# A change to a kernel

A Trainium2 kernel in raw Bass. Each change is traced through the code before it is run; then its result is given, and at the end why.

## The inputs

From the reference program:

~~~python
D_MODEL = 2048
BATCH = 1
SEQ = 256
DEPTH = 1
DEC_BATCH = 8
DEC_SEQ = 1
PAST_LEN = 2048
PAGE_SIZE = 128
HEAD_DIM = 128
HEADS_PER_GROUP = 4
ATT_GROUPS = ((128, 1), (512, 4), (2048, 16))
N_ATT_GROUPS = len(ATT_GROUPS)
N_ATT_HEADS = N_ATT_GROUPS * HEADS_PER_GROUP
ATT_WIDTH = N_ATT_HEADS * HEAD_DIM
ATT_OUT_WIDTH = HEADS_PER_GROUP * HEAD_DIM
ATT_SCALE = HEAD_DIM ** -0.5
ROPE_THETA = 10000.0
QBLOCK = 128
SSM_WIDTH = D_MODEL // 2
SSM_GROUP = 16
SSM_GROUPS = SSM_WIDTH // SSM_GROUP
SSM_STATE = 64
D_FF = ((8 * D_MODEL // 3 + 127) // 128) * 128
IN_WIDTH = 3 * ATT_WIDTH + SSM_WIDTH + 2 * D_MODEL
RMS_EPS = 1e-6
kernel_name = "dilated_attn_s5_gated_macaron_step"
~~~

The reference program's inputs, by name, type and shape:

~~~text
x_prompt: float32 [1, 256, 2048]
x_sample: float32 [8, 1, 2048]
cache_kv_w128: float32 [1, 8, 2, 128, 4, 128]
cache_kv_w512: float32 [1, 8, 2, 512, 4, 128]
cache_kv_w2048: float32 [1, 8, 2, 2048, 4, 128]
state_ssm_re: float32 [1, 8, 64, 64]
state_ssm_im: float32 [1, 8, 64, 64]
ffn1_norm: float32 [1, 2048]
ffn1_w_gate: float32 [1, 2048, 5504]
ffn1_w_up: float32 [1, 2048, 5504]
ffn1_w_down: float32 [1, 5504, 2048]
mix_norm: float32 [1, 2048]
w_in: float32 [1, 2048, 9728]
q_norm: float32 [1, 12, 128]
k_norm: float32 [1, 12, 128]
ssm_lambda_re: float32 [1, 64, 64]
ssm_lambda_im: float32 [1, 64, 64]
ssm_log_dt: float32 [1, 64]
ssm_b_re: float32 [1, 64, 64, 16]
ssm_b_im: float32 [1, 64, 64, 16]
ssm_c_re: float32 [1, 64, 16, 64]
ssm_c_im: float32 [1, 64, 16, 64]
ssm_d: float32 [1, 1024]
glu_w: float32 [1, 1024, 1024]
glu_b: float32 [1, 1024]
w_attn_branch: float32 [1, 512, 2048]
w_ssm_branch: float32 [1, 1024, 2048]
w_out: float32 [1, 2048, 2048]
ffn2_norm: float32 [1, 2048]
ffn2_w_gate: float32 [1, 2048, 5504]
ffn2_w_up: float32 [1, 2048, 5504]
ffn2_w_down: float32 [1, 5504, 2048]
~~~

## The kernel

This version passes the check below. Parts that the changes do not touch are left out, as marked.

~~~python
import numpy as np
import concourse.bass as bass
from concourse import mybir
D = 2048
P = 128
KD = D // P
NT = 256
NS = 8
T = NT + NS
FF = 5504
HD = 128
NSLOT = 4
GROUPS = ((128, 1), (512, 4), (2048, 16))
NG = len(GROUPS)
NH = NG * NSLOT
# ... lines 16 to 22 left out
UOFF = 3 * NH * HD
# ... lines 24 to 45 left out
V_NORM, V_HEAD, V_GLU, NV = (0, 16, 32), 48, 72, 80
# ... lines 47 to 107 left out
def build_layer(nc, A, O):
# ... lines 109 to 118 left out
    def tile(name, shape, dt=f32, at=None):
        if at is None:
            at = region(4 * int(np.prod(shape[1:])))
        return nc.alloc_sbuf_tensor_at(name, shape, dt, offset=at)
# ... lines 123 to 133 left out
    rstd = tile("rstd", [P, T])
    sd = tile("sd", [P, T])
    ident, mean_w, head_w, ones = (tile(n, [P, P]) for n in ("ident", "mean_w", "head_w", "ones"))
    vec = tile("vec", [P, NV])
    small = tile("small", [P, 4])
    eps_t, halfpi_t = small[:, 0:1], small[:, 1:2]
    RX = region(CH)
    x_t = tile("x_t", [P, KD, T], f32, RX)
    u4, att_v, qb1 = tiles(RX, CH, ("u4", [P, NTILE, NS + NB + NS]),
                           ("att_v", [P, NSLOT, T]),
                           ("qb1", [P, NSLOT * HD]))
    RG = region(2 * CH)
    xg_hi, xg_lo = tiles(RG, 2 * CH, ("xg_hi", [P, KD, T], f32r), ("xg_lo", [P, KD, T], f32r))
    s_hi, s_lo, zs_v = tiles(RG, 2 * CH, ("s_hi", [P, SC, T], f32r), ("s_lo", [P, SC, T], f32r), ("zs_v", [P, SC, T]))
    y_rows = tile("y_rows", [P, 3, D], f32, RG)
    RA = region(2 * CH)
    act_hi, act_lo = tiles(RA, 2 * CH, ("act_hi", [P, KD, T], f32r), ("act_lo", [P, KD, T], f32r))
    x_rows = tile("x_rows", [P, 3, D], f32, RA)
    gates = tile("gates", [P, 2 * KD, T], f32, RA)
    masks, probs, probs_t, dec_p, dec_diag = tiles(
        RA + CH, CH, ("masks", [P, NG * (P + NT)]), ("probs", [P, NG * (P + NT)]),
        ("probs_t", [P, 9, P]), ("dec_p", [NS * NSLOT, NG * P + NG]), ("dec_diag", [NS * NSLOT, NG, NS * NSLOT]))
    RT = region(5 * 8 * T)
    gate_v, up_v, silu_v, hid_v, sq_v = tiles(RT, 40 * T, *((n, [P, 2, T]) for n in ("gate_v", "up_v", "silu_v", "hid_v", "sq_v")))
    prod = [tile(f"prod{k}", [P, NSLOT, HD], f32, RT + 8 * T * (k + 1)) for k in range(2)]
    sv = tile("sv", [P, 2, 4 * NB], f32, RT + 24 * T)
    squares_v = [sq_v, hid_v]
    att_hi, att_lo = tiles(RT + 8 * T, 32 * T, ("att_hi", [P, NSLOT, T], f32r), ("att_lo", [P, NSLOT, T], f32r))
    RQ = region(8 * T)
# ... lines 163 to 169 stand in the diff
                      ("v_tok", [P, 2, NH * HD]))
    tab0, tab1, z_out, d_tmp, z_in, xs, p_tmp = tiles(
        RM, QKV, ("tab0", [P, TB]), ("tab1", [P, TB]), ("z_out", [P, 2, 4 * NB]), ("d_tmp", [P, 2, 4 * NB]), ("z_in", [P, 2, 4 * NB]),
        ("xs", [P, 2, 4, NS + 1 + NB]), ("p_tmp", [P, 2, 4 * NB]))
    tab = [tab0, tab1]
    zs_hi, zs_lo, yt_v = tiles(RM, QKV, ("zs_hi", [P, SC, T], f32r), ("zs_lo", [P, SC, T], f32r), ("yt_v", [P, SC, T]))
    RR = region(4 * (SC * T + 2 * T + 2 * 512 + 512))
    RRN = top[0] - RR
    u_t, cs, k_rows, s_rows = tiles(RR, RRN, ("u_t", [P, SC, T]), ("cs", [P, 2, T]), ("k_rows", [P, 2, 512]), ("s_rows", [P, 512]))
    ku = [tile(f"ku{k}", [P, NSLOT * HD], f32, RR + 2048 * k) for k in range(4)]
    vu = [tile(f"vu{k}", [P, NSLOT * HD], f32, RR + 2048 * k) for k in range(6)]
    xnew, xtmp, st_rows = tiles(RR, RRN, ("xnew", [P, 2, 256]), ("xtmp", [P, 3, 256]), ("st_rows", [P, 6, P]))
    em_tab, ctmp, b_in, c_in = tiles(RM, top[0] - RM, ("em_tab", [P, 3, NTILE, NB]),
                                           ("ctmp", [P, 2, NTILE, NB // 2]), ("b_in", [P, 2, NTILE, 16]),
                                           ("c_in", [P, 2, SC, 64]))
    prm, pw, npowi, wf, scr = tiles(RM + 40960, top[0] - RM - 40960, ("prm", [P, 4 * NTILE]), ("pw", [P, 2, NTILE, LAGS]),
                                   ("npowi", [P, NTILE, LAGS]), ("wf", [P, 2, NTILE, STEP]), ("scr", [P, 26, NTILE]))
    vec_rows, prm_rows, log_dt, x0_rows = tiles(RM, 4096, ("vec_rows", [P, P]), ("prm_rows", [P, P]), ("log_dt", [P, 2]),
                                                ("x0_rows", [P, 2, 2, P]))
    BASE2 = 4 * (2 * NTILE * NB + NTILE * NB + 2 * NTILE * NB // 2)
    pre, bb_t, ca5, kbig, ca_tmp, im_tmp, c_exp, c_t, b_tmp = tiles(
        RM, BASE2, ("pre", [P, 2, 4, STEP, 2, 16]), ("bb_t", [P, 1024]), ("ca5", [P, 4, 2, LAGS * 32]), ("kbig", [P, 4, P]),
        ("ca_tmp", [P, 2, 4, LAGS * 32]), ("im_tmp", [P, 2, 4, LAGS * 32]),
        ("c_exp", [P, 2, 2, 64]), ("c_t", [P, 2, 4, 32]), ("b_tmp", [P, 2, 4, STEP, 16]))
    x0_t = tile("x0_t", [P, 2, NS, NTILE])
    s_new = tile("s_new", [P, 2, NTILE, NS])
    x_fin = tile("x_fin", [P, 2, NTILE])
    sc_dec = tile("sc_dec", [P, NG, NS, NSLOT])
    kq = tile("kq", [P, NG, NS, NSLOT])
    v_new = tile("v_new", [P, NG, NS, NSLOT])
    qk_new = tile("qk_new", [P, 2, NG, NS, NSLOT])
    pt_dec = tile("pt_dec", [P, NG, NS * NSLOT])
    att_new = tile("att_new", [P, NG, NS * NSLOT])
    stat = tile("stat", [P, 16])
    a_t = tile("a_t", [P, 2, NTILE])
    gm = tile("gm", [P, 2])
    pa = nc.alloc_psum_tensor("pa", [P, 4, 512], f32)
    pb = nc.alloc_psum_tensor("pb", [P, 4, 512], f32)
    ssm_tab = nc.dram_tensor("ssm_tab", [SC, P, TB], f32).ap()
    q_dram = nc.dram_tensor("q_dram", [NG * NS, NSLOT * HD], f32).ap()
    kv_dram = nc.dram_tensor("kv_dram", [2, NG, NS, NSLOT * HD], f32).ap()
    x_dram = nc.dram_tensor("x_dram", [P, KD * T], f32).ap()
    def sems(names):
        return [nc.alloc_semaphore(n) for n in names.split()]
    slab_loaded = [nc.alloc_semaphore(f"slab_loaded{k}") for k in range(RING)]
    hi_ready, lo_ready, slab_used, evacuated = sems("hi_ready lo_ready slab_used evacuated")
    const_ready, samples_loaded, vec_loaded, vec_t, vec_ready, rows_t, x_ready = sems(
        "const_ready samples_loaded vec_loaded vec_t vec_ready rows_t x_ready")
    rows_loaded = [nc.alloc_semaphore(f"rows_loaded{k}") for k in range(4)]
    sq_ready, ssq_ready, ssq_zero, xhi_ready, xlo_ready = sems("sq_ready ssq_ready ssq_zero xhi_ready xlo_ready")
    mean_ready, sd_ready, rstd_ready = sems("mean_ready sd_ready rstd_ready")
    gate_ready, silu_ready, hid_ready, acthi_ready, actlo_ready = sems("gate_ready silu_ready hid_ready acthi_ready actlo_ready")
    par_loaded, dt_loaded, dt_rows, prm_t, prm_ready, dt_ready = sems("par_loaded dt_loaded dt_rows prm_t prm_ready dt_ready")
    angles_ready, trig_ready, den_ready, inv_ready, step_done = sems("angles_ready trig_ready den_ready inv_ready step_done")
    tab_stored, e_stored, b_loaded, pre_ready, bb_done, bbt_ready, ca_ready, ca_im_ready, k_done, kbig_ready = sems(
# ... lines 225 to 232 stand in the diff
    qb_loaded = [nc.alloc_semaphore(f"qb_loaded{k}") for k in range(2)]
    vu_loaded = [nc.alloc_semaphore(f"vu_loaded{k}") for k in range(2)]
    prod_ready, sc_ready, kq_ready, ds_done, dmax_ready, dexp_ready, dec_step, diag_ready, dt_done, dec_ready = sems(
        "prod_ready sc_ready kq_ready ds_done dmax_ready dexp_ready dec_step diag_ready dt_done dec_ready")
    vs_ready, v_step, v_sum_ready, pv_done, pv_read = sems("vs_ready v_step v_sum_ready pv_done pv_read")
    s_done, sm_ready, sm_step, nmax_ready, exp_ready, inv_sum, pn_ready, p_t, pt_ready, att_done, att_read = sems(
        "s_done sm_ready sm_step nmax_ready exp_ready inv_sum pn_ready p_t pt_ready att_done att_read")
    tab_loaded = [nc.alloc_semaphore(f"tab_loaded{k}") for k in range(2)]
    xs_zero, su_done, sv_ready, zr_ready, zi_step, zr_step, scan_ready, xi_ready, xr_ready, y_done, y_read = sems(
        "xs_zero su_done sv_ready zr_ready zi_step zr_step scan_ready xi_ready xr_ready y_done y_read")
    yt_loaded, yl_loaded, gelu_ready, zhi_ready, zlo_ready, sgl_ready, shi_ready, slo_ready = sems(
        "yt_loaded yl_loaded gelu_ready zhi_ready zlo_ready sgl_ready shi_ready slo_ready")
    xnew_step, st_t, st_rows_ready = sems("xnew_step st_t st_rows_ready")
    att_hi_ready, att_lo_ready, sig_ready, prod_s, m_ready, x_back = sems("att_hi_ready att_lo_ready sig_ready prod_s m_ready x_back")
    yt_ready, yrow_ready, stored = sems("yt_ready yrow_ready stored")
    def q_end(name):
        return PH[name].slab0 + PH[name].iters * PH[name].slabs
# ... lines 250 to 257 stand in the diff
    new_caches = [O["kv128_s"][0], O["kv512_s"][0], O["kv2048_s"][0]]
    prompt_kv = [O["kv128_p"][0, 0], O["kv512_p"][0, 0], O["kv2048_p"][0, 0]]
    UNIT_LOAD, UNIT_USE = 17, 13
    UNITS = [(g, b) for g in range(NG) for b in range(NS)]
    E0, M0 = TB_E, TB_M
    block = nc.Block()
    with block:
        @block.sync
        def _(sync):
            n_stored = [0]
            def put(ph, i, j, src, kt=KS, mt=256):
                slot, turn, n = ph.slab(i, j)
                if not below(n, RING):
                    sync.wait_ge(lo_ready, n - (RING - 1))
                dst = raw[:, slot, 0:kt, :]
                if mt == P:
                    dst = raw[:, slot, :, :].rearrange("p a (b m) -> p (a b) m", b=2)
                sync.dma_start(dst, src.rearrange("(k p) m -> p k m", p=P)).then_inc(slab_loaded[slot], 16)
            def cols(w, row, rows, col, width=256):
                return w[row:row + rows, bass.ds(col, width)]
            def shift(g, row, rows, times=1):
                src = caches[g][:, :, bass.ds(row + 1, rows)].rearrange("b t n h d -> (b t) n (h d)")
                dst = new_caches[g][:, :, bass.ds(row, rows)].rearrange("b t n h d -> (b t) n (h d)")
                sync.dma_start(dst, src).then_inc(stored, 16)
                n_stored[0] += 16 * times
            def x_columns(k):
                part = slice(k * D // 4, (k + 1) * D // 4)
                sync.dma_start(x_rows[:, 0:2, part], A["x_prompt"][0].rearrange("(b p) d -> p b d", p=P)[:, :, part]).then_inc(rows_loaded[k], 16)
            def peeled(ph, peel, body):
# ... lines 287 to 326 left out
            for name, col0 in (("u", UOFF), ("q", 0), ("k", NH * HD), ("v", 2 * NH * HD), ("gates_a", GOFF)):
                ph = PH[name]
                for i in range(ph.iters):
                    for j in range(4):
# ... lines 331 to 357 left out
                        if 0 <= v_slab - UNIT_LOAD < len(UNITS):
                            n = v_slab - UNIT_LOAD
                            g, b = UNITS[n]
                            if n == 0:
                                sync.wait_ge(u4_loaded, 16 * 24)
                                sync.wait_ge(rows_stored, QK_STORED)
                                sync.wait_ge(qk_ready, 2 * NH)
# ... lines 365 to 376 left out
            def gates_b(i, ph=PH["gates_b"]):
                for j in range(8):
                    put(ph, i, j, cols(w_in, 512 * (j % 4), 512, GOFF + D + i * 512 + 256 * (j // 4)))
                    if j in (1, 5):
                        h = j // 4
                        if below(i, 1):
                            if h == 0:
                                sync.wait_ge(prod_ready, len(UNITS))
                                sync.wait_ge(qk_ready, 2 * NH)
# ... lines 386 to 439 left out
        def _(act):
# ... lines 441 to 448 left out
            def split_x(c, odd, cnt, gain0, ready, count):
# ... lines 450 to 452 left out
                for u in range(2):
                    ins = act.activation(xg_hi[:, bass.ds(2 * c + u, 1), :], x_t[:, bass.ds(2 * c + u, 1), :],
                                         ACT.Copy, scale=vec[:, bass.ds(gain0 + 2 * c + u, 1)])
                ins.then_inc(xhi_ready, 1)
                act.activation(squares_v[odd][:], x_t[:, bass.ds(2 * c, 2), :], ACT.Square).then_inc(sq_ready, 1)
            def first_hi(c):
                act.wait_ge(rows_t, c + 1)
                for u in range(2):
                    k = 2 * c + u
                    ins = act.activation(xg_hi[:, k:k + 1, :], pb[:, k:k + 1, 0:T], ACT.Copy, scale=vec[:, k:k + 1])
# ... lines 463 to 468 left out
            def root(r):
                act.wait_ge(mean_ready, r + 1)
                act.activation(sd[:], pb[:, 0, 0:T], ACT.Sqrt, bias=eps_t).then_inc(sd_ready, 1)
            def ssm_params(i, j):
                if i == 1 and j == 2:
                    act.wait_ge(prm_t, 1)
                    act.activation(vec[:, KD:NV], pb[:, 1, P + KD:P + NV], ACT.Copy).then_inc(prm_ready, 1)
# ... lines 476 to 497 left out
            def ffn(f):
                names = [f"up{f}0", f"down{f}0", f"up{f}1", f"down{f}1", f"up{f}2", f"single{f}", f"down{f}2"]
                for nm in names:
# ... lines 501 to 514 left out
                    def up(i):
                        h, tile0 = HID0[nm] + i, 10 if w == 1 else 2 * i
                        for j in range(ph.slabs):
                            split_hi(ph, i, j + LEAD)
                            first = nm == "up00" and below(i, 1)
                            if first and j < 2:
                                for c in (2 * j + 4, 2 * j + 5):
                                    split_x(c, c % 2, c, V_NORM[0], x_ready, c + 1)
                            if first and 2 <= j < 5:
                                more_loads(2 * j - 2)
                                more_loads(2 * j - 1)
                            if j == (4 if first else 1) and below(i, 1) and nm in ("up00", "up10"):
                                root(2 * f)
                            if below(i, 2) and nm == "up00":
                                ssm_params(i, j)
                            if j == (6 if first else half - 1):
                                act.wait_ge(gate_ready, h + 1)
                                act.activation(silu_v[:, 0:w], gate_v[:, 0:w], ACT.Silu).then_inc(silu_ready, 1)
                            if nm == "up01":
                                store_table(i, j)
                            if nm == "up01" and j == 4:
                                act.wait_ge(bb_done, i + 1)
                                if not below(i, 1):
                                    act.wait_ge(tab_stored, 48 * i)
                                    act.wait_ge(k_done, i)
                                act.activation(bb_t[:], pb[:, 0:2, :].rearrange("p a b -> p (a b)"), ACT.Copy)
                                act.activation(c_t[:].rearrange("p a b c -> p (a b c)"), pb[:, 2, 0:256], ACT.Copy).then_inc(bbt_ready, 1)
                            if j == ph.slabs - 1:
                                act.wait_ge(hid_ready, h + 1)
                                act.activation(act_hi[:, bass.ds(tile0, w), :], hid_v[:, 0:w], ACT.Copy).then_inc(acthi_ready, 1)
                    loop(act, ph, up, 2 if nm == "up00" else 1 if nm in ("up10", "up01") else 0)
                    if nm == "up01":
                        store_table(SC, 1)
            def head_sq_root(x, j):
# ... lines 549 to 564 stand in the diff
                        if e >= 12:
                            act.activation(v_tok[:, :, 256 * (e - 12):256 * (e - 11)], rows, ACT.Copy).then_inc(rows_ready, 1)
                            continue
                        if e % 2 == 0 and e > 6:
                            act.wait_ge(rows_stored, 8 * (e - 6))
                        t0 = 1 if e < 8 else 0
                        act.activation(k_rows[:, t0:2, c0:c0 + 256], rows[:, t0:2], ACT.Copy).then_inc(rows_ready, 1)
                if (x, j) == (14, 0):
                    act.wait_ge(qk_ready, 2 * NH)
                    for kv in range(2):
                        for g in range(NG):
                            n = kv * NH + g * NSLOT
                            ins = act.activation(qk_new[:, kv, g], qk[:, n:n + NSLOT, NT:T].rearrange("p h b -> p b h"), ACT.Copy)
                    ins.then_inc(qk_new_ready, 1)
                if (x, j) == (14, 1):
                    act.wait_ge(samples_t, 1)
                    act.activation(s_rows[0:SAMPLES, 0:2 * HD], pb[0:SAMPLES, 3, 0:2 * HD], ACT.Copy).then_inc(samples_ready, 1)
                if (x, j) == (18, 2):
                    act.wait_ge(samples_t, 2)
                    act.activation(s_rows[0:SAMPLES, 2 * HD:3 * HD], pb[0:SAMPLES, 3, 0:HD], ACT.Copy).then_inc(samples_ready, 1)
            def attention(i, j):
                h = i // 2
                if i % 2 == 0 and j == 1:
                    act.wait_ge(nmax_ready, h + 1)
                    act.activation(probs[:, 0:NG * P], probs[:, 0:NG * P], ACT.Exp, bias=stat[:, 2:3], accum_out=stat[:, 4:5])
                    act.activation(probs[:, NG * P:], probs[:, NG * P:], ACT.Exp, bias=stat[:, 3:4], accum_out=stat[:, 5:6]).then_inc(exp_ready, 1)
                if i % 2 == 0 and j == 3:
                    act.wait_ge(inv_sum, h + 1)
                    act.activation(probs[:, 0:NG * P], probs[:, 0:NG * P], ACT.Copy, scale=stat[:, 6:7])
# ... lines 594 to 601 left out
                if i == 5 and j == 0:
                    act.wait_ge(dmax_ready, 1)
                    act.activation(dec_p[:], pb[0:32, 3, 0:NG * P + NG], ACT.Exp, bias=stat[0:32, 9:10], scale=SCALE,
# ... lines 605 to 667 left out
            act.activation(small[:, 2:3], eps_t, ACT.Copy)
# ... lines 669 to 709 left out
            def glu(i, ph=PH["glu"]):
                for j in range(4):
                    split_hi(ph, i, j + LEAD)
                    if j % 2 == 1:
# ... lines 714 to 717 left out
                        for u in range(2):
                            ins = act.activation(gate_v[:, u], pa[:, 2 * ph.banks(i, g) + u, 0:T], ACT.Sigmoid,
                                                 bias=vec[:, V_GLU + 2 * c + u:V_GLU + 2 * c + u + 1])
                        ins.then_inc(sgl_ready, 1)
                        act.wait_ge(evacuated, ph.group(i, g) + 1)
                        act.activation(s_hi[:, 2 * c:2 * c + 2], up_v[:], ACT.Copy).then_inc(shi_ready, 1)
# ... lines 724 to 750 left out
        def _(dve):
# ... lines 752 to 757 left out
            def split_x(c, cnt, gain0):
                dve.wait_ge(xhi_ready, cnt + 1)
                for u in range(2):
                    k = 2 * c + u
                    ins = dve.scalar_tensor_tensor(xg_lo[:, bass.ds(k, 1), :], x_t[:, bass.ds(k, 1), :],
                                                   vec[:, bass.ds(gain0 + k, 1)], xg_hi[:, bass.ds(k, 1), :].bitcast(f32),
                                                   ALU.mult, ALU.subtract)
                ins.then_inc(xlo_ready, 1)
            def first_lo(c):
                dve.wait_ge(xhi_ready, c + 1)
                for u in range(2):
                    k = 2 * c + u
                    ins = dve.scalar_tensor_tensor(xg_lo[:, k:k + 1, :], pb[:, k:k + 1, 0:T], vec[:, k:k + 1],
# ... lines 771 to 779 left out
            def root(r):
                dve.wait_ge(sd_ready, r + 1)
                dve.reciprocal(rstd[:], sd[:]).then_inc(rstd_ready, 1)
# ... lines 783 to 822 left out
            def ffn(f):
                for nm in [f"up{f}0", f"down{f}0", f"up{f}1", f"down{f}1", f"up{f}2", f"single{f}", f"down{f}2"]:
# ... lines 825 to 842 left out
                    def up(i):
                        h, a, tile0 = HID0[nm] + i, ACT0[nm] + i, 10 if w == 1 else 2 * i
                        first = nm == "up00" and below(i, 1)
                        for j in range(ph.slabs):
# ... lines 847 to 859 left out
                            if nm == "up00" and not below(i, 1) and below(i, 2) and j == 7:
                                dve.wait_ge(den_ready, 1)
                                dve.reciprocal(scr[:, 12], scr[:, 11]).then_inc(inv_ready, 1)
                            if nm == "up01":
                                ssm_table(i, j)
                            if j == (6 if first else half - 1):
                                b = 2 * ph.banks(i, 0)
                                dve.wait_ge(slab_used, ph.slab(i, j)[2] + 1)
                                dve.tensor_tensor(gate_v[:, 0:w], pa[:, b:b + w, 0:T], rstd[:, None, :].to_broadcast([P, w, T]),
                                                  ALU.mult).then_inc(gate_ready, 1)
                                dve.wait_ge(gate_ready, h + 1)
                                dve.sem_inc(evacuated, 1)
                            if j == ph.slabs - 1:
                                times_rstd(up_v[:, 0:w], ph, i, 1, j, w).then_inc(evacuated, 1)
                                dve.wait_ge(evacuated, ph.group(i, 1) + 1)
                                dve.wait_ge(silu_ready, h + 1)
                                dve.tensor_tensor(hid_v[:, 0:w], silu_v[:, 0:w], up_v[:, 0:w], ALU.mult).then_inc(hid_ready, 1)
                                dve.wait_ge(acthi_ready, a + 1)
                                dve.tensor_tensor(act_lo[:, bass.ds(tile0, w), :], hid_v[:, 0:w],
                                                  act_hi[:, bass.ds(tile0, w), :].bitcast(f32), ALU.subtract).then_inc(actlo_ready, 1)
                    loop(dve, ph, up, 2 if nm == "up00" else 1 if nm in ("up10", "up01") else 0)
            def permuted(ap):
                return ap[:, :, 0:NT].rearrange("p u (c s) -> p u s c", s=STEP)
            def u_out(ph, i):
                b = 2 * ph.banks(i, 0)
                dve.wait_ge(slab_used, ph.slab(i, 3)[2] + 1)
                if i == 0:
                    dve.wait_ge(tab_stored, 16 * 3 * SC)
                    dve.wait_ge(e_stored, 16 * SC)
                dst = u_t[:, 2 * i:2 * i + 2, 0:NT].rearrange("p u (s c) -> p u s c", s=STEP)
                dve.tensor_tensor(dst, permuted(pa[:, b:b + 2, :]),
                                  rstd[:, None, 0:NT].to_broadcast([P, 2, NT]).rearrange("p u (c s) -> p u s c", s=STEP), ALU.mult)
                dve.tensor_tensor(u_t[:, 2 * i:2 * i + 2, NT:T], pa[:, b:b + 2, NT:T],
# ... lines 893 to 906 stand in the diff
                    dve.wait_ge(s_done, h + 1)
                    if h:
                        dve.wait_ge(p_t, h)
                    n0 = NG * P
                    dve.scalar_tensor_tensor(probs[:, 0:n0], pb[:, 0, 0:n0], SCALE, masks[:, 0:n0], ALU.mult, ALU.add)
                    dve.scalar_tensor_tensor(probs[:, n0:], pb[:, 1:3, :].rearrange("p a b -> p (a b)")[:, 0:NG * NT], SCALE,
                                             masks[:, n0:], ALU.mult, ALU.add).then_inc(sm_ready, 1)
                    dve.wait_ge(sm_ready, h + 1)
                    dve.tensor_reduce(stat[:, 0:1], probs[:, 0:n0], AX.X, ALU.max)
                    dve.tensor_reduce(stat[:, 1:2], probs[:, n0:], AX.X, ALU.max).then_inc(sm_step, 1)
                    dve.wait_ge(sm_step, h + 1)
                    dve.tensor_scalar(stat[:, 2:4], stat[:, 0:2], -1.0, None, ALU.mult).then_inc(nmax_ready, 1)
                if i % 2 == 0 and j == 2:
                    dve.wait_ge(exp_ready, h + 1)
                    dve.reciprocal(stat[:, 6:8], stat[:, 4:6]).then_inc(inv_sum, 1)
            dstep = Chain(dve, dec_step)
            def decode(i, j):
                n = NG * P
                if (i, j) == (4, 3):
                    dve.wait_ge(ds_done, 1)
                    dstep(dve.tensor_reduce(stat[0:32, 8:9], pb[0:32, 3, 0:n + NG], AX.X, ALU.max))
                    dve.tensor_scalar(stat[0:32, 9:10], stat[0:32, 8:9], -SCALE, None, ALU.mult).then_inc(dmax_ready, 1)
                if (i, j) == (5, 1):
                    dve.wait_ge(dexp_ready, 1)
                    dstep(dve.reciprocal(stat[0:32, 11:12], stat[0:32, 10:11]))
                    dstep(dve.tensor_scalar(dec_p[:], dec_p[:], stat[0:32, 11:12], None, ALU.mult))
                    for g in range(NG):
                        ins = dve.tensor_scalar(dec_diag[:, g, :], ident[0:32, 0:32], dec_p[:, n + g:n + g + 1], None, ALU.mult)
                    ins.then_inc(diag_ready, 1)
# ... lines 936 to 987 left out
                    if j % 4 == 3:
                        g = j // 4
                        if below(i, 1) and g == 0:
                            dve.wait_ge(att_done, NSLOT)
                        times_rstd(gates[:, bass.ds(KD + 4 * i + 2 * g, 2), :], ph, i, g, j).then_inc(evacuated, 1)
            dve.memset(eps_t, EPS)
            dve.memset(head_w[:], 1.0 / HD)
            dve.memset(ones[:], 1.0)
            dve.memset(mean_w[:], 1.0 / D).then_inc(const_ready, 1)
            dve.wait_ge(vec_t, 1)
            dve.tensor_copy(vec[:, 0:KD], pb[:, 3, 0:KD]).then_inc(vec_ready, 1)
            dve.wait_ge(vec_ready, 1)
            for c in range(2):
                first_lo(c)
                split_lo(PH["up00"], 0, c)
            split_lo(PH["up00"], 0, 2)
            x_out(2)
            x_out(3)
            split_x(2, 2, V_NORM[0])
            split_x(3, 3, V_NORM[0])
            ffn(0)
            for name in ("u", "q", "k", "v", "gates_a"):
                ph = PH[name]
                for i in range(ph.iters):
                    x = XQ.get(name, -99) + i
                    for j in range(4):
                        split_lo(ph, i, j + LEAD)
                        if name == "u" and i == 0 and j == 1:
                            root(1)
# ... lines 1017 to 1024 stand in the diff
                            dve.wait_ge(prod_ready, n + 1)
                            dve.tensor_reduce(sc_dec[:, g, b, :], prod[n % 2][:], AX.X, ALU.add).then_inc(sc_ready, 1)
                        if j == 3 and name == "u":
                            u_out(ph, i)
                        elif j == 3 and name == "gates_a":
                            times_rstd(gates[:, 2 * i:2 * i + 2, :], ph, i, 0, j).then_inc(evacuated, 1)
                        elif j == 3:
                            if 1 <= x <= NH:
                                dve.wait_ge(t1_ready, 2 * x)
                            elif x > NH:
                                dve.wait_ge(heads_t, x - 6)
                            times_rstd(gate_v[:], ph, i, 0, j).then_inc(evacuated, 1)
                            if name == "v":
                                dve.wait_ge(evacuated, pair_group(x) + 1)
                                dve.tensor_copy(v_new[:, i // 2, :, 2 * (i % 2):2 * (i % 2) + 2].rearrange("p b h -> p h b"), gate_v[:, :, NT:T]).then_inc(v_new_ready, 1)
            loop(dve, PH["gates_b"], gates_b, 1, 1)
            ph = PH["attn_branch"]
            for i in range(2):
                for g in range(4):
                    split_lo(ph, i, g + LEAD)
                    c, b = 4 * i + g, 2 * ph.banks(i, g)
                    dve.wait_ge(slab_used, ph.slab(i, g)[2] + 1)
                    dve.wait_ge(sig_ready, c + 1)
                    dve.tensor_tensor(gates[:, 2 * c:2 * c + 2, :], pa[:, b:b + 2, 0:T], gates[:, 2 * c:2 * c + 2, :],
                                      ALU.mult).then_inc(evacuated, 1)
                    if i == 1 and g >= 2:
                        half = slice(4 * g - 8, 4 * g - 4)
                        dve.wait_ge(zhi_ready, g - 1)
                        dve.tensor_tensor(zs_lo[:, half], zs_v[:, half], zs_hi[:, half].bitcast(f32), ALU.subtract).then_inc(zlo_ready, 1)
            ph = PH["glu"]
            for i in range(2):
                for j in range(4):
                    split_lo(ph, i, j + LEAD)
                    if j % 2 == 1:
# ... lines 1059 to 1062 left out
                        dve.tensor_tensor(up_v[:], zs_v[:, 2 * c:2 * c + 2], gate_v[:], ALU.mult).then_inc(evacuated, 1)
                        dve.wait_ge(shi_ready, c + 1)
                        dve.tensor_tensor(s_lo[:, 2 * c:2 * c + 2], up_v[:], s_hi[:, 2 * c:2 * c + 2].bitcast(f32),
# ... lines 1066 to 1070 left out
            def ssm_branch(i, ph=PH["ssm_branch"]):
                for j in range(4):
# ... lines 1073 to 1075 left out
                    if j % 2 == 1:
# ... lines 1077 to 1082 left out
                        dve.tensor_tensor(up_v[:, :, 0:NT].rearrange("p u (c s) -> p u s c", s=STEP),
                                          pa[:, b:b + 2, 0:NT].rearrange("p u (s c) -> p u s c", s=STEP),
                                          sig[:, :, 0:NT].rearrange("p u (c s) -> p u s c", s=STEP), ALU.mult).then_inc(prod_s, 1)
                        dve.tensor_tensor(up_v[:, :, NT:T], pa[:, b:b + 2, NT:T], sig[:, :, NT:T], ALU.mult).then_inc(evacuated, 1)
# ... lines 1087 to 1090 left out
                        dve.tensor_tensor(hid_v[:], up_v[:], gates[:, bass.ds(2 * c, 2), :], ALU.add).then_inc(m_ready, 1)
# ... lines 1092 to 1104 left out
        def _(pe):
# ... lines 1106 to 1197 left out
            def ffn(f):
                xn = 2 * f
                for nm in [f"up{f}0", f"down{f}0", f"up{f}1", f"down{f}1", f"up{f}2", f"single{f}", f"down{f}2"]:
# ... lines 1201 to 1218 left out
                            slot, turn, n = ph.slab(0, j)
                            pe.wait_ge(lo_ready, n + 1)
                            for kk in range(8):
                                k = kh * 8 + kk
                                ins = tile_products(pa[:, 2 * ph.banks(0, g), 0:T], slot, kk // 2, 0, xg_hi[:, k, :], xg_lo[:, k, :],
                                                    k == 0, k == KD - 1, m0=P * (kk % 2))
                            ins.then_inc(slab_used, 1)
                    else:
                        def up(i):
                            first = nm == "up00" and below(i, 1)
                            for j in range(8):
                                g, s = (j % 2, j // 2) if first else (j // 4, j % 4)
                                if s == 0:
                                    open_group(ph, i, g)
                                if g == 0:
                                    pe.wait_ge(xlo_ready, 8 * xn + 2 * s + (1 if first and j == 0 else 2))
                                if first and j == 0:
                                    first_products(ph)
                                else:
                                    slab_products(ph, i, j, g, xg_hi, xg_lo, KS * s, KS, s == 0, s == 3)
                                if first and j < 3:
                                    turn_in(2 * j + 2)
                                    turn_in(2 * j + 3)
                                if j == (5 if first else 2) and below(i, 1) and nm in ("up00", "up10"):
                                    mean_square(xn)
                                if nm == "up00" and below(i, 2):
                                    ssm_setup(i, j)
                                if nm == "up01":
                                    ssm_table(i, j)
# ... lines 1248 to 1260 stand in the diff
                            pe.wait_ge(evacuated, pair_group(e) + 1)
                        if e > 6:
                            pe.wait_ge(rows_ready, e - 6)
                        if e == 17:
                            pe.wait_ge(sm_ready, 1)
                        for u in range(2):
                            src = qk[:, 2 * e + u, :] if e < 12 else gate_v[:, u, :]
                            for t in range(1 if e in (6, 7) else 0, 2):
                                ins = pe.transpose(pb[:, 2, 256 * t + P * u:256 * t + P * (u + 1)], src[:, t * P:(t + 1) * P], ident[:])
                        ins.then_inc(heads_t, 1)
                if (x, j) == (14, 1):
                    pe.wait_ge(qk_new_ready, 1)
                    for kv in range(2):
                        ins = pe.transpose(pb[0:SAMPLES, 3, kv * HD:(kv + 1) * HD], qk_new[:, kv].rearrange("p g b h -> p (g b h)"), ident[:])
                    ins.then_inc(samples_t, 1)
                if (x, j) == (18, 2):
                    pe.wait_ge(v_new_ready, 6)
                    pe.wait_ge(samples_ready, 1)
                    pe.transpose(pb[0:SAMPLES, 3, 0:HD], v_new[:].rearrange("p g b h -> p (g b h)"), ident[:]).then_inc(samples_t, 1)
            def attention(i, j):
                h = i // 2
                if i % 2 == 0 and j == 0:
                    pe.wait_ge(qk_ready, 2 * NH)
                    pe.wait_ge(*((rows_ready, 11) if h == 0 else (pt_ready, h)))
                    for g in range(NG):
                        q, k = qk[:, NSLOT * g + h, :], qk[:, NH + NSLOT * g + h, :]
                        pe.matmul(pb[:, 0, g * P:(g + 1) * P], q[:, 0:P], k[:, 0:P], start=True, stop=True)
                        ins = pe.matmul(pb[:, 1 + g // 2, (g % 2) * NT:(g % 2 + 1) * NT], q[:, P:NT], k[:, 0:NT], start=True, stop=True)
                    ins.then_inc(s_done, 1)
                if i % 2 == 1 and j == 0:
                    pe.wait_ge(pn_ready, h + 1)
                    if h == 0:
                        pe.wait_ge(rows_ready, 12)
# ... lines 1294 to 1312 left out
            def decode(i, j):
                if (i, j) == (4, 2):
# ... lines 1315 to 1319 left out
                    for g in range(NG):
                        ins = pe.matmul(pb[0:32, 3, NG * P + g:NG * P + g + 1], kq[:, g].rearrange("p b h -> p (b h)"), ones[:, 0:1],
                                        start=True, stop=True)
                    ins.then_inc(ds_done, 1)
                if (i, j) == (6, 2):
# ... lines 1325 to 1328 left out
                    pe.matmul(pb[:, 3, P:P + 96], ones[0:32, :], dec_diag[:].rearrange("p a b -> p (a b)"),
                              start=True, stop=True).then_inc(dt_done, 1)
            def gates_b(i, ph=PH["gates_b"]):
                for j in range(8):
# ... lines 1333 to 1363 left out
                        ins.then_inc(su_done, 1)
                    if j in (2, 6):
                        h = j // 4
                        k = 2 * i + h
                        pe.wait_ge(v_sum_ready, k + 1)
                        if below(i, 1) and h == 0:
                            pe.wait_ge(att_read, NSLOT)
                        else:
                            pe.wait_ge(pv_read, k)
                        for hh in range(NSLOT):
                            ins = pe.matmul(pb[:, 3, hh:hh + 1], vu[3 * h][:, hh * HD:(hh + 1) * HD], ones[:, 0:1],
                                            start=True, stop=True)
                        ins.then_inc(pv_done, 1)
            pe.wait_ge(const_ready, 2)
            pe.wait_ge(vec_loaded, 16)
            pe.transpose(pb[:, 3, 0:KD], vec_rows[0:KD, :], ident[0:KD, 0:KD]).then_inc(vec_t, 1)
            for c in range(2):
                turn_in(c)
            ffn(0)
            for name in ("u", "q", "k", "v", "gates_a"):
                ph = PH[name]
                for i in range(ph.iters):
                    x = XQ.get(name, -99) + i
                    open_group(ph, i, 0)
                    for j in range(4):
                        if name == "u":
                            pe.wait_ge(xlo_ready, 8 + 2 * j + 2)
                        slab_products(ph, i, j, 0, xg_hi, xg_lo, KS * j, KS, j == 0, j == 3)
                        if name == "u" and i == 0 and j == 2:
# ... lines 1393 to 1398 stand in the diff
                            decode(i, j)
            loop(pe, PH["gates_b"], gates_b, 1, 1)
            ph = PH["attn_branch"]
            pe.wait_ge(att_lo_ready, 1)
            for i in range(2):
                for g in range(4):
                    open_group(ph, i, g)
                    slab_products(ph, i, g, g, att_hi, att_lo, 0, KS, True, True)
            ph = PH["glu"]
            for i in range(2):
                for j in range(4):
                    if j % 2 == 0:
                        open_group(ph, i, j // 2)
                    pe.wait_ge(zlo_ready, j % 2 + 1)
                    slab_products(ph, i, j, j // 2, zs_hi, zs_lo, KS * (j % 2), KS, j % 2 == 0, j % 2 == 1)
                    if (i, j) == (0, 2):
                        pe.wait_ge(xnew_step, 8)
                        for ri in range(2):
                            for blk in range(2):
                                m = 2 * ri + blk
                                pe.transpose(pb[:, 0, m * P:(m + 1) * P], xnew[:, ri, blk * P:(blk + 1) * P], ident[:])
                        for ri in range(2):
                            ins = pe.transpose(pb[0:32, 1, ri * P:(ri + 1) * P], x_fin[:, ri, :], ident[:])
                        ins.then_inc(st_t, 1)
            def ssm_branch(i, ph=PH["ssm_branch"]):
                for j in range(4):
                    if j % 2 == 0:
                        open_group(ph, i, j // 2)
                    if below(i, 1):
# ... lines 1428 to 1441 left out
        def _(pool):
# ... lines 1443 to 1577 left out
            def heads(x):
                for u in range(2):
                    n = 2 * x + u
                    pool.wait_ge(t1_ready, n + 1)
                    if n:
                        pool.wait_ge(qk_ready, n)
                    for k, (to, frm) in enumerate(((0, 64), (64, 0))):
                        pool.tensor_tensor(silu_v[to:to + 64, u], up_v[frm:frm + 64, u], cs[frm:frm + 64, 1], ALU.mult).then_inc(rot_ready, 1)
                        pool.wait_ge(rot_ready, 2 * n + k + 1)
                    pool.tensor_tensor(qk[:, n], up_v[:, u], cs[:, 0], ALU.mult).then_inc(cos_ready, 1)
                    pool.wait_ge(cos_ready, n + 1)
                    pool.tensor_tensor(qk[:, n], qk[:, n], silu_v[:, u], ALU.add).then_inc(qk_ready, 1)
            def store_prompt(kv, g):
                pool.wait_ge(rows_ready, 6 * kv + 2 * g + 2)
# ... lines 1592 to 1603 left out
            for x in range(NH):
# ... lines 1605 to 1617 left out
            q_s = qk[:, 0:NH, NT:T].rearrange("p (g h) b -> p g b h", g=NG)
            k_s = qk[:, NH:2 * NH, NT:T].rearrange("p (g h) b -> p g b h", g=NG)
# ... lines 1620 to 1694 left out
~~~

## The check

Each version is built for the chip and then run in the instruction-level simulator with its race detector on. The run must end, and the outputs must be finite and agree with the reference within bounds. A version can fail by a data race, a semaphore race, a deadlock, NaN or inf, wrong values, a read of memory that it has not written, or a refusal by the build. The simulator fills memory that was never written with NaN and refuses most reads of bytes that still belong to an earlier tile.

## Change 1, to the kernel above

~~~diff
--- before.py
+++ after.py
@@ -163,7 +163,8 @@
     ssq = tile("ssq", [P, 2, T], f32, RQ)
     qb0 = tile("qb0", [P, NSLOT * HD], f32, RT + 32 * T)
     qb = [qb0, qb1]
-    head_sd = tile("head_sd", [P, 2, T], f32, RQ)
+    head_sd = tile("head_sd", [P, 2 * T // 4], f32, RQ)
+    QT = T // 4
     QKV = 4 * (2 * NH * T + 2 * NH * HD)
     RM = region(QKV)
     qk, v_tok = tiles(RM, QKV, ("qk", [P, 2 * NH, T]),
@@ -225,8 +226,8 @@
         "tab_stored e_stored b_loaded pre_ready bb_done bbt_ready ca_ready ca_im_ready k_done kbig_ready")
     ca_step, k_step = sems("ca_step k_step")
     u_ready, u4_zero, u4_loaded, spilled, const_loaded = sems("u_ready u4_zero u4_loaded spilled const_loaded")
-    head_sq, stat_done, head_sd_ready, head_inv, t1_ready, rot_ready, cos_ready, qk_ready = sems(
-        "head_sq stat_done head_sd_ready head_inv t1_ready rot_ready cos_ready qk_ready")
+    head_sq, stat_done, head_sd_ready, head_inv, inv_wide, t1_ready, rot_ready, cos_ready, qk_ready = sems(
+        "head_sq stat_done head_sd_ready head_inv inv_wide t1_ready rot_ready cos_ready qk_ready")
     heads_t, rows_ready, rows_stored, v_new_ready, samples_t, samples_ready, qk_new_ready = sems(
         "heads_t rows_ready rows_stored v_new_ready samples_t samples_ready qk_new_ready")
     ku_loaded = [nc.alloc_semaphore(f"ku_loaded{k}") for k in range(4)]
@@ -250,8 +251,8 @@
     XQ = {"q": 0, "k": 6, "v": 12, "gates_a": 18}
     def pair_group(x):
         return PH["q"].group0 + x
-    def turned_pairs(x):
-        return [x - 2] * (6 <= x - 2 < 12) + [x - 1] * (12 <= x - 1 < 18)
+    def turned_pairs(x, j):
+        return [x - 3] * (j == 1 and 6 <= x - 3 < 12) + [x - 1] * (j == 2 and 12 <= x - 1 < 18)
     K_STORED, QK_STORED, ROWS_STORED = 48, 80, 144
     SAMPLES = NG * NS * NSLOT
     caches = [A["cache_kv_w128"][0], A["cache_kv_w512"][0], A["cache_kv_w2048"][0]]
@@ -549,16 +550,16 @@
                 if j == 1 and 1 <= x <= NH:
                     act.wait_ge(stat_done, x)
                     if x >= 2:
-                        act.wait_ge(t1_ready, 2 * (x - 1))
-                    act.activation(head_sd[:], pb[:, 0:2, 0:T], ACT.Sqrt, bias=eps_t).then_inc(head_sd_ready, 1)
+                        act.wait_ge(inv_wide, x - 1)
+                    act.activation(head_sd[:], pb[:, 0, 0:2 * QT], ACT.Sqrt, bias=eps_t).then_inc(head_sd_ready, 1)
                 if j == 3 and x < NH:
                     act.wait_ge(evacuated, pair_group(x) + 1)
                     if x:
                         act.wait_ge(stat_done, x)
                     act.activation(sq_v[:], gate_v[:], ACT.Square).then_inc(head_sq, 1)
             def head_rows(x, j):
-                if j == 3:
-                    for e in turned_pairs(x):
+                if j in (1, 2):
+                    for e in turned_pairs(x, j):
                         c0 = 256 * (e % 2)
                         act.wait_ge(heads_t, e - 5)
                         rows = pb[:, 2, :].rearrange("p (a b) -> p a b", a=2)
@@ -893,14 +894,17 @@
                                   rstd[:, None, NT:T].to_broadcast([P, 2, NS]), ALU.mult).then_inc(u_ready, 1)
                 dve.wait_ge(u_ready, i + 1)
                 dve.sem_inc(evacuated, 1)
-            def head(x, u):
+            def head_inverse(x):
                 dve.wait_ge(head_sd_ready, x + 1)
-                dve.reciprocal(head_sd[:, u], head_sd[:, u]).then_inc(head_inv, 1)
-                dve.wait_ge(head_inv, 2 * x + u + 1)
-                if x and u == 0:
+                dve.reciprocal(head_sd[:], head_sd[:]).then_inc(head_inv, 1)
+            def head(x):
+                dve.wait_ge(inv_wide, x + 1)
+                if x:
                     dve.wait_ge(qk_ready, 2 * x)
-                dve.scalar_tensor_tensor(up_v[:, u], gate_v[:, u], vec[:, V_HEAD + 2 * x + u:V_HEAD + 2 * x + u + 1],
-                                         head_sd[:, u], ALU.mult, ALU.mult).then_inc(t1_ready, 1)
+                for u in range(2):
+                    dve.scalar_tensor_tensor(up_v[:, u].rearrange("p (q c) -> p q c", q=4), gate_v[:, u].rearrange("p (q c) -> p q c", q=4),
+                                             vec[:, V_HEAD + 2 * x + u:V_HEAD + 2 * x + u + 1], pb[:, :, QT * u:QT * u + QT],
+                                             ALU.mult, ALU.mult).then_inc(t1_ready, 1)
             def attention(i, j):
                 h = i // 2
                 if i % 2 == 0 and j == 0:
@@ -1017,8 +1021,10 @@
                         if name == "gates_a":
                             attention(i, j)
                             decode(i, j)
-                        if j >= 2 and 1 <= x <= NH:
-                            head(x - 1, j - 2)
+                        if j == 2 and 1 <= x <= NH:
+                            head_inverse(x - 1)
+                        if j == 3 and 1 <= x <= NH:
+                            head(x - 1)
                         n = ph.slab0 + 4 * i + j - PH["v"].slab0 - UNIT_USE
                         if 0 <= n < len(UNITS):
                             g, b = UNITS[n]
@@ -1248,13 +1254,24 @@
                         loop(pe, ph, up, 2 if nm == "up00" else 1 if nm in ("up10", "up01") else 0)
             def head_stats(x):
                 pe.wait_ge(head_sq, x)
-                pe.wait_ge(*((sd_ready, 2) if x == 1 else (head_sd_ready, x - 1)))
+                pe.wait_ge(*((sd_ready, 2) if x == 1 else (t1_ready, 2 * (x - 1))))
                 for u in range(2):
-                    ins = pe.matmul(pb[:, u, 0:T], head_w[:], sq_v[:, u, :], start=True, stop=True)
+                    for q in range(4):
+                        ins = pe.matmul(pb[32 * q:32 * q + 32, 0, QT * u:QT * u + QT], head_w[:, 0:32], sq_v[:, u, QT * q:QT * q + QT],
+                                        start=True, stop=True)
                 ins.then_inc(stat_done, 1)
+            def inverse_to_all(x):
+                pe.wait_ge(head_inv, x)
+                if x >= 9:
+                    pe.wait_ge(rows_ready, x - 8)
+                for q in range(4):
+                    ins = pe.matmul(pb[:, q, 0:2 * QT], ones[32 * q:32 * q + 1, :], head_sd[32 * q:32 * q + 1, :], start=True, stop=True)
+                ins.then_inc(inv_wide, 1)
             def heads_to_rows(x, j):
-                if j == 3:
-                    for e in turned_pairs(x):
+                if j in (1, 2):
+                    for e in turned_pairs(x, j):
+                        if x == NH + 1:
+                            pe.wait_ge(t1_ready, 2 * NH)
                         if e < 12:
                             pe.wait_ge(qk_ready, 2 * e + 2)
                         else:
@@ -1393,6 +1410,8 @@
                             mean_square(1)
                         if j == 1 and 1 <= x <= NH:
                             head_stats(x)
+                        if j == 2 and 1 <= x <= NH:
+                            inverse_to_all(x)
                         heads_to_rows(x, j)
                         if name == "gates_a":
                             attention(i, j)
~~~

### Trace

1. Inventory of the diff.
 - Hunk 1: `head_sd` shrinks from `[P, 2, T]` to `[P, 132]` at RQ, and `QT` = 264 // 4 = 66.
 - Hunk 2: a new semaphore, `inv_wide`.
 - Hunk 3: `turned_pairs(x, j)` gives x-3 at j == 1 for k pairs and x-1 at j == 2 for v pairs. Before, it gave x-2 and x-1, both at j == 3.
 - Hunk 4 (scalar engine): Sqrt reads `pb[:, 0, 0:132]` and waits on `inv_wide`; `head_rows` moves to j 1 and 2.
 - Hunk 5 (vector engine): `head` is split into `head_inverse` and a wide `head` that reads all four pb banks.
 - Hunk 6: the vector calls are at j == 2 and j == 3.
 - Hunk 7 (tensor engine): `head_stats` writes four column tiles of bank 0; `inverse_to_all` writes banks 0 to 3; `heads_to_rows` moves to j 1 and 2, with an extra wait at x == 13.
 - Hunk 8: the call of `inverse_to_all` at j == 2, before `heads_to_rows`.

2. Layout of the statistics. `head_stats` writes quadrant q of bank 0, columns 66u to 66u+65, from `sq_v[:, u, QT * q:QT * q + QT]`. Partition 32q therefore holds head u, tokens 66q to 66q+65. The stationary operand `head_w[:, 0:32]` has K = 128 and M = 32, so the output starts at partition 0, 32, 64 or 96, which the Trainium skill's tensor engine page allows as column tiles. The second u has start set and clears bits in the same quadrant, but its columns are disjoint and nothing accumulates, so the data of the first u stay. All 128 partitions of columns 0 to 131 are written before Sqrt reads them.

3. The broadcast. `ones[32 * q:32 * q + 1, :]` is [1, 128] and `head_sd[32 * q:32 * q + 1, :]` is [1, 132], both starting at the same partition. Output bank q, columns 0 to 131, on all partitions. The four matmuls use different row tiles, and each has its own bank, which meets the PSUM page's rule that different row tiles are not able to access the same PSUM bank at the same time. 132 fp32 columns fit a bank. `ones` is written by the memset that precedes `const_ready`.

4. Does `head` read the right element? `pb[:, :, QT * u:QT * u + QT]` is [P, 4, 66]; element (q, c) is the inverse for token 66q + c of head u. `gate_v[:, u]` split with q = 4 gives token 66q + c as well. The shapes match, and only one tensor input is in PSUM.

5. Reuse of `head_sd` and bank 0. Trip x = 1: stats wait `sd_ready` 2, Sqrt waits `stat_done` 1, reciprocal waits `head_sd_ready` 1, broadcast waits `head_inv` 1, `head(0)` waits `inv_wide` 1 and raises `t1_ready` to 2. Trip x = 2: stats wait `t1_ready` 2, so the vector reads of banks 0 to 3 are finished; Sqrt waits `inv_wide` 1, so the matmul reads of `head_sd` are finished. At x = 12 the values are 22 and 11. `gate_v` is rewritten at j == 3 after `t1_ready` 2x. This chain closes.

6. Is bank 2 shared safely between the broadcast and the turned rows? At x = 9, j = 1, `head_stats(9)` waits `t1_ready` 16 first, so the previous reads of bank 2 are over when pair 6 is transposed. Then `inverse_to_all(9)` waits `rows_ready` 1, after the scalar copy of pair 6. At x = 12 it waits 4, after pair 9. At x = 13 no `head_stats` runs, and the new `pe.wait_ge(t1_ready, 2 * NH)` covers `head(11)`. No conflict on these lines.

7. The order of pairs must now be run by hand, because the counters `heads_t` and `rows_ready` are positional. At j == 1, x = 9, 10, 11, 12, 13, 14 give e = 6, 7, 8, 9, 10, 11. At j == 2, x = 13 to 18 give e = 12 to 17. In program order that is 6, 7, 8, 9, 10 (x = 13, j = 1), 12 (x = 13, j = 2), 11 (x = 14, j = 1), 13, and on. Before the change x = 13 gave `[11] + [12]`, so the order was ascending. Pairs 11 and 12 have now changed places.

8. Do the waits tolerate that? The tensor engine has `if e > 6: pe.wait_ge(rows_ready, e - 6)`.
 - e = 10 needs `rows_ready` 4, met by pairs 6 to 9. The transposes raise `heads_t` to 5.
 - The scalar engine at x = 13, j = 1 waits `heads_t` 5. It also waits `rows_stored` 32; `store_prompt` for k groups 0 and 1 waits `rows_ready` 2 and 4, already reached, though the lines of its stores are left out. It then copies and raises `rows_ready` to 5.
 - e = 12 at x = 13, j = 2 needs `rows_ready` 6. Only five increments have been issued.

9. Can a sixth increment come from elsewhere? On the scalar engine the next `head_rows` trip is also e = 12, and it first waits `act.wait_ge(heads_t, e - 5)`, that is 7. `heads_t` stands at 5, and its sixth increment lies behind the tensor engine's wait. Pair 11 sits at x = 14 on both queues, behind these waits. The printed increments of `rows_ready` are one per pair, and the totals agree with the consumers: `store_prompt` of the last v group waits 6 + 4 + 2 = 12, and attention waits 11 and 12. No spare increment exists.

10. So the tensor queue stands at `rows_ready` >= 6 and the scalar queue at `heads_t` >= 7, each behind the other. Both queues are in order, so no schedule avoids it. The vector engine then stops too, at x = 13, j = 3, with `dve.wait_ge(heads_t, x - 6)` = 7.

11. Remaining places: no space grows, since `head_sd` shrinks. In the earlier trips x = 1 to 12 the j = 2 broadcast waits only on work issued at j = 1 or at the start of j = 2 on the other engines, so no cycle forms sooner. First users of banks 2 and 3 before x = 1 are partly in left-out lines; the printed lines show no fault there.

12. Weighing: the arithmetic and the PSUM sharing hold. The swapped pairs 11 and 12 block the tensor and scalar engines in the first v iterations on every schedule. The forecast is a deadlock at x = 13, j = 2.

Verdict before the run: it deadlocks (chance of passing: 3 in 100).

### Result

The version deadlocked.

~~~text
DeadlockException: Deadlock detected!
simulate(): machine quiescent with 42 timeline(s) still parked — deadlock:
  core 0 I-1037: parked on SemWait { wait: SyncWait { sync_type: semaphore, id: 105, ant_name: Some("lo_ready"), wait_mode: sem_ge_imm, wait_value: Some(335), wait_reg: None }, receive_overhead_ns: 0 }
  core 0 I-11713: parked on SemWait { wait: SyncWait { sync_type: semaphore, id: 170, ant_name: Some("rows_ready"), wait_mode: sem_ge_imm, wait_value: Some(6), wait_reg: None }, receive_overhead_ns: 29 }
~~~

## Trying a fix

Steps 7 to 10 found it: `rows_ready` 6 in the message is the tensor engine's wait for pair 12; `lo_ready` 335 is the loader behind it. Pair 11 must precede pair 12, so `turned_pairs`, shared by both engines, must yield 11 first at x = 13, j = 2.

~~~diff
--- before.py
+++ after.py
@@ -253,5 +253,5 @@
         return PH["q"].group0 + x
     def turned_pairs(x, j):
-        return [x - 3] * (j == 1 and 6 <= x - 3 < 12) + [x - 1] * (j == 2 and 12 <= x - 1 < 18)
+        return [x - 3] * (j == 1 and 6 <= x - 3 < 11) + [x - 2] * (j == 2 and x - 2 == 11) + [x - 1] * (j == 2 and 12 <= x - 1 < 18)
     K_STORED, QK_STORED, ROWS_STORED = 48, 80, 144
     SAMPLES = NG * NS * NSLOT
~~~

At x = 13, j = 2 both queues now handle 11, then 12. Pair 11 waits for `rows_ready` 5 and raises `heads_t` to 6; its copy raises `rows_ready` to 6, which releases pair 12. The wait for `qk_ready` 24 comes earlier in x = 13 than in the original, but `head(11)` was issued at x = 12. Bank 2 is free through `t1_ready` 24. The remaining risk is a fault in the v iterations that the deadlock hid. Chance of passing: 84 in 100.

The patched version passed the check.

The pass confirms that the patch cures the order of the pairs in the simulator; the patched version was not run on a chip. It gives up the separate turn for pair 11, which now shares j == 2 with pair 12. "`rows_ready` 6 in the message is the tensor engine's wait" is only likely: `store_prompt(0, 2)` waits for 6 too. Calling the loader "behind it" rests on left-out lines. `t1_ready` 24 frees bank 2 only of the reads by `head(11)`; for pair 11 the copy of pair 10 must be over as well, and the wait for `rows_ready` 5 covers that.

## Why change 1 failed

The rule comes from the code: counts computed from the pair number, such as `e - 6` and `e - 5`, hold only if the pairs are issued in ascending order. It is not enough that both queues share one order. Before the change, `turned_pairs` joined the k pair and the v pair of a trip in one list at j == 3, k first, which kept the order ascending.

A chip would hang as well (not run): the circular wait is in the program, and the Trainium skill's hang page names unsatisfiable semaphore waits as a cause.

The trace in hindsight. The forecast was right. Steps 7 to 9 decided it, and their numbers recount correctly. Step 10's stop of the vector engine at `heads_t` 7 rests on left-out lines: `split_lo(ph, i, j + LEAD)` stands before that wait at j == 3 and may park first. Step 8 says openly that the store lines are left out. The patched version's pass supports, in the simulator, the layout and bank-sharing checks of steps 2 to 6; it says nothing about the chip.

To carry over. When a change reschedules items whose waits use positional counts such as `e - 6`, list the whole issue order, above all where two schedules meet, and check that it still ascends.
